# A change to a kernel

A Trainium2 kernel in raw Bass. Each change is traced through the code before it is run; then its result is given, and at the end why.

## The inputs

From the reference program:

~~~python
D_MODEL = 1024
BATCH = 1
SEQ = 512
DEPTH = 1
PLE_DIM = 256
EPS = 1e-6
GM_WIDTH = 512
GM_GROUPS = 8
GM_CHUNK = 128
HG_HEADS = 4
HG_KEY = 128
HG_VAL = 128
HG_CHUNK = 64
HG_KW = HG_HEADS * HG_KEY
HG_VW = HG_HEADS * HG_VAL
IN_SPLITS = [GM_WIDTH, GM_WIDTH, HG_KW, HG_KW, HG_VW, HG_VW, D_MODEL, D_MODEL]
IN_COLS = sum(IN_SPLITS)
N_GROUPS = 4
EXP_PER_GROUP = 8
N_EXPERTS = N_GROUPS * EXP_PER_GROUP
TOP_K = 2
D_EXPERT = 512
MOE_BLOCK = 128
CHUNK = 64
Q_BLOCK = 128
SB_HEADS = 8
SB_HEAD_DIM = 64
SB_WIDTH = SB_HEADS * SB_HEAD_DIM
GLA_HEADS = 4
GLA_KEY_WIDTH = D_MODEL // 2
GLA_VALUE_WIDTH = D_MODEL
GLA_DK = GLA_KEY_WIDTH // GLA_HEADS
GLA_DV = GLA_VALUE_WIDTH // GLA_HEADS
GLA_GATE_RANK = 16
GLA_GATE_TAU = 16.0
D_FF = 4 * D_MODEL
SPLIT_SIZES = (SB_WIDTH, SB_WIDTH, SB_WIDTH,
               GLA_KEY_WIDTH, GLA_KEY_WIDTH, GLA_VALUE_WIDTH, GLA_VALUE_WIDTH, GLA_GATE_RANK,
               D_MODEL, D_MODEL)
_drawn_inputs = setup_inputs
def setup_inputs(seed=0):
    out = dict(first_inputs(seed))
    for name, value in second_inputs(seed + 1).items():
        if name != "x":
            out[name + "_2"] = value
    return out
def setup_inputs(seed=0):
    import zlib
    import numpy as np
    out = dict(_drawn_inputs(seed))
    spreads = {}
    factors = {'gm_ln_g': 8.0,
     'gm_ln_b': 27.722,
     'hg_lb_param': 4.399,
     'g_ple': 5.382,
     'norm_mix_2': 3.531,
     'b_gate_up_2': 3.983,
     'gla_norm_2': 21.502,
     'norm_mlp_2': 10.646,
     'norm_final_2': 8.046}
    for name, (base, spread) in spreads.items():
        noise = np.random.default_rng([zlib.crc32(name.encode()), seed]).standard_normal(out[name].shape)
        drawn = base * np.exp(spread * noise) if base else spread * noise
        out[name] = __import__('jax').numpy.asarray(drawn.astype(out[name].dtype))
    for name, factor in factors.items():
        out[name] = (out[name] * factor).astype(out[name].dtype)
    return out
~~~

## The kernel

This version passes the check below. Parts that the changes do not touch are left out, as marked.

~~~python
from contextlib import ExitStack
import concourse.bass as bass
from concourse import mybir
ALU = mybir.AluOpType
ACT = mybir.ActivationFunctionType
F32 = mybir.dt.float32
F32R = mybir.dt.float32r
I32 = mybir.dt.int32
AX = mybir.AxisListType
ds = bass.ds
P = 128
EPS = 1e-6
HUGE = 3.0e38
class Gemm:
    def __init__(self, after, units, chunks, taker, ktiles=4):
        self.taker, self.after = taker, after
# ... lines 17 to 22 left out
class Chain:
    def __init__(self, eng, sem):
        self.eng, self.sem, self.n = eng, sem, 0
# ... lines 26 to 29 left out
    def settle(self):
        self.eng.wait_ge(self.sem, self.n if self.turn is None else self.turn * self.per + self.n)
# ... lines 32 to 37 left out
def two_blocks(nc, A, out):
    T, D = A["x"].shape[1:]
    NT, KT = T // P, D // P
# ... lines 41 to 51 left out
    SBH, SBD = 8, 64
# ... lines 53 to 84 left out
    for _ in range(HALVES):
# ... lines 86 to 90 left out
    with ctx:
# ... lines 92 to 96 left out
        def sem(name):
            return ctx.enter_context(nc.semaphore(name))
# ... lines 99 to 108 left out
        ident = small("ident", [P, P])
# ... lines 110 to 148 left out
        act_lo = at("act_lo", 21, [P, KT, T], F32R)
# ... lines 150 to 154 left out
        xn_at = {n: at(f"xn_{n}", page, [P, NT, D]) for n, page in xn_at.items()}
        xn_at.update({n: xn_at[2] for n in (3, 4, 5)})
        gain = at("gain", F + 48, [P, D])
        gain_4 = at("gain_4", F + 44, [P, D])
# ... lines 159 to 164 left out
        ga_fm = at("ga_fm", F + 24, [P, KT, T])
        gb_fm = at("gb_fm", F + 32, [P, KT, T])
# ... lines 167 to 183 left out
        xn_hi = at("xn_hi", 21, [P, NT, D], F32R)
        xn_lo = at("xn_lo", 41, [P, NT, D], F32R)
        xgT = at("xgT", 13, [P, KT, P])
        sel = at("sel", 15, [P, NT, P], F32R)
# ... lines 188 to 190 left out
        xg_first = at("xg_first", F + 48, [P, D])
        xg_next = at("xg_next", 35, [P, D])
        y_hi_sb = at("y_hi_sb", F + 48, [P, D], F32R)
        y_lo_sb = at("y_lo_sb", 19, [P, D], F32R)
# ... lines 195 to 199 left out
        route_f = at("route_f", 33, [P, KT, ROUTED])
        routed_T = at("routed_T", 13, [P, KT, T])
# ... lines 202 to 228 left out
        gain_2 = at("gain_2", F + 0, [P, D])
        xg_tm = at("xg_tm", F + 8, [P, NT, D])
        pg_stage = at("pg_stage", F + 4, [P, 4, 512])
        ple_tm = at("ple_tm", F + 16, [P, NT, D])
        sg_t = [at(f"sg_t{j}", F + 24 + j, [P, 512]) for j in range(4)]
        sq_tm = at("sq_tm", F + 28, [P, NT, D])
        ple_stage = at("ple_stage", 29, [P, PD // P, D])
# ... lines 236 to 238 left out
        ple_hi = at("ple_hi", 37, [P, PD // P, D], F32R)
        ple_lo = at("ple_lo", 49, [P, PD // P, D], F32R)
# ... lines 241 to 243 left out
        gv_tm = at("gv_tm", F + 12, [P, NT, D])
# ... lines 245 to 251 left out
        low_f = at("low_f", F + 20, [P, KT, P])
        low_hi = at("low_hi", F + 22, [P, KT, P], F32R)
        low_lo = at("low_lo", F + 24, [P, KT, P], F32R)
# ... lines 255 to 266 left out
        go_all = at("go", F + 20, [P, KT, T])
        go = [go_all[:, (n + KT // 2) % KT, :] for n in range(KT)]
# ... lines 269 to 271 left out
        gs_fm = at("gs_fm", F + 12, [P, KT, T])
        gg_fm = at("gg_fm", F + 4, [P, KT, T])
        mix_hi = at("mix_hi", F + 20, [P, KT, T], F32R)
        mix_lo = at("mix_lo", F + 28, [P, KT, T], F32R)
# ... lines 276 to 280 left out
        bank = [ctx.enter_context(nc.psum_tensor(f"bank{b}", [P, 512], F32)) for b in range(8)]
        gb, mb = bank[:4], bank[4:]
# ... lines 283 to 309 left out
        AT_YO = AT_MERGED + KT
        AT_YG = AT_YO + NH
        AT_MIX = AT_YG + KT
        merged = sem("merged")
        route_in, logits_done = sem("route_in"), sem("logits_done")
        r_expd = sem("r_expd")
        r_shift, r_pool = sem("r_shift"), sem("r_pool")
        picked, ranked, routed = sem("picked"), sem("ranked"), sem("routed")
        xn_hi_done, xn_lo_done = sem("xn_hi_done"), sem("xn_lo_done")
# ... lines 319 to 324 stand in the diff
        y_hi_out, y_lo_out = sem("y_hi_out"), sem("y_lo_out")
        spread_done, moe_added = sem("spread_done"), sem("moe_added")
        extra_in = sem("extra_in")
        ring_in = [sem(f"ring_in{j}") for j in range(6)]
# ... lines 329 to 364 left out
        SB_STEPS = NT * (SBH // 2)
        def sb_spare(n):
            return mb[1 if n % NT == 2 else 3][:, 3 * P:4 * P]
        def gla_bank(n):
# ... lines 369 to 382 stand in the diff
        def col(i):
            return slice(i, i + 1) if isinstance(i, int) else ds(i, 1)
        @block.sync
        def _(sp):
            def load_chunk(c, s, w, cols, kc, ktiles=4):
# ... lines 388 to 392 left out
                src = w[kc * 512:kc * 512 + ktiles * P, cols].rearrange("(k p) n -> p k n", p=P)
                sp.dma_start(w_stage[s][:, 0:ktiles, :], src).then_inc(w_loaded[s], 16)
            def load_unit(g, u, w, col):
                for kc in range(g.chunks):
                    c = g.chunk0 + u * g.chunks + kc
                    load_chunk(c, c % 2, w, slice(col, col + 512), kc, g.ktiles)
# ... lines 399 to 407 left out
            def load_gain(n, g):
                if n in (2, 4):
                    dst, done = (gain_2, gain_2_in) if n == 2 else (gain_4, gain_4_in)
                    sp.dma_start(dst[:, :], g.rearrange("(o d) -> o d", o=1).broadcast_to([P, D])).then_inc(done, 16)
                    return
                if n == 5:
                    sp.wait_ge(y_lo, AT_YG + KT)
                elif n:
                    sp.wait_ge(n_xn, NT * (2 if n == 3 else n))
                sp.dma_start(gain[:, :], g.rearrange("(o d) -> o d", o=1).broadcast_to([P, D]))\
# ... lines 418 to 422 left out
            for b, done in ((0, first_rows_in), (1, w_loaded[0])):
                rows = w_in[b * 2 * P:(b + 1) * 2 * P, 512:2 * 512]
                sp.dma_start(w_stage[0][:, 2 * b:2 * b + 2, :], rows.rearrange("(k p) n -> p k n", p=P)).then_inc(done, 16)
            for t in range(1, NT):
                sp.dma_start(x[:, t, :], x_dram[t]).then_inc(x_in[t], 16)
            load_chunk(1, 1, w_in, slice(512, 2 * 512), 1)
# ... lines 429 to 437 left out
            def piece_used(n, j, whole=False):
                if j < 8:
                    sp.wait_ge(up_done, n * 4 + (j // 2 + 1))
                elif j < 10 and not whole:
# ... lines 442 to 444 left out
            def load_piece(j, e0, dst=None, done=None):
# ... lines 446 to 448 left out
                if j < 8:
                    w = A["w1"] if j < 4 else A["w3"]
                    rows = w[0, ds(e, 1), :, :].rearrange("e (p k) n -> p (e k) n", k=KT)[:, 4 * h:4 * h + 4, :]
                else:
                    rows = A["w2"][0, ds(e, 1), :, :].rearrange("e (p k) n -> p (e k) n", k=4)[:, 2 * h:2 * h + 2, :]
                dst, done = (ring[j], ring_in[j // 2]) if dst is None else (dst, done)
                sp.dma_start(dst[:, :, :].rearrange("p k n -> p (k n)"), rows.rearrange("p k n -> p (k n)"))\
                    .then_inc(done, 16)
            sp.wait_ge(y_lo, AT_MERGED + KT)
# ... lines 458 to 490 left out
            load_chunk(g_pg.chunk0, 0, A["w_pg"][0], slice(0, 512), 0)
# ... lines 492 to 504 left out
            sp.dma_start(pg_stage[:, :, :], A["w_pg"][0, 512:D, 0:512].rearrange("(k p) n -> p k n", p=P))\
# ... lines 506 to 522 left out
            for s in range(2):
                sp.wait_ge(gates_stored[s], 16 * KT)
            sp.wait_ge(gl_o, KT)
            for gates, half, done in ((gs_fm, gates_dram[0:KT], sb_gate_in),
                                      (gg_fm, gates_dram[KT:2 * KT], gla_gate_in)):
                sp.dma_start(gates[:, :, :], half.rearrange("k p t -> p k t")).then_inc(done, 16)
# ... lines 529 to 541 left out
        def _(pool):
# ... lines 543 to 545 left out
            own.did(pool.memset(ident[:, :], 0.0))
# ... lines 547 to 551 left out
            pool.affine_select(out=ident[:, :], in_=ident[:, :], compare_op=ALU.not_equal, fill=1.0,
# ... lines 553 to 663 left out
        def _(act):
# ... lines 665 to 681 left out
            def sum_squares(n, t):
                own.did(act.activation(xn_at[n][:, t, :], x[:, t, :], ACT.Square, accum_out=ssq[:, t:t + 1]))
                own.settle()
                act.activation(rstd[:, t:t + 1], ssq[:, t:t + 1], ACT.Sqrt, bias=eps_col[:, 0:1],
                               scale=1.0 / D).then_inc(n_sd, 1)
# ... lines 687 to 708 left out
            def first_high(b, done):
                act.wait_ge(done, 16)
# ... lines 711 to 743 left out
            for u, (dst, func) in enumerate(((f_fm, ACT.Sigmoid), (q_fm, ACT.Silu),
# ... lines 745 to 751 left out
                prev = (dst, func)
# ... lines 753 to 781 left out
            for t in range(NT):
                scores_out(t)
                if t == 1:
                    evac_unit(g_ga.chunk1 - 1, lambda j: act.activation(ga_fm[:, 4 + j, :], gb[j][:, :], ACT.Sigmoid))
# ... lines 786 to 793 left out
            evac_unit(g_gb.chunk1 - 1, lambda j: act.activation(gb_fm[:, 4 + j, :], gb[j][:, :], ACT.Sigmoid))
# ... lines 795 to 818 left out
            def half_square(u, t, sums):
                half = slice(u * 512, (u + 1) * 512)
                return act.activation(squared[t % 3][:, :], x[:, t, half], ACT.Square, scale=float(D) ** -0.5,
# ... lines 822 to 834 left out
            def row_high(t):
                act.activation(xn_hi[:, t, :], xn_at[1][:, t, :], ACT.Copy).then_inc(xn_hi_done, 1)
# ... lines 837 to 847 left out
            root(2)
            routed_out(0)
            row_high(0)
            root(3)
# ... lines 852 to 859 stand in the diff
            act.wait_ge(r_shift, 2)
            act.activation(r_d[:, :], r_top[1][:, :], ACT.Exp).then_inc(r_expd, 1)
# ... lines 862 to 873 stand in the diff
                                       ACT.Copy).then_inc(rows_out, 1)
                def embedding_high():
                    for b in range(2):
                        act.wait_ge(p_turned, b + 1)
                        act.activation(pT_hi[:, b, :], mb[b][:, :], ACT.Copy).then_inc(p_hi, 1)
                    act.activation(ple_hi[:, :, :], ple_stage[:, :, :], ACT.Copy).then_inc(p_hi, 1)
                def pair(i, first=False, last=False):
                    n = pair_number(i, r)
                    if last and r is None:
                        embedding_high()
                    act.wait_ge(up_done, n * 4 + 2)
                    if first and r is None:
# ... lines 886 to 890 left out
                    if not last:
                        rows(n + 1)
                    if first:
                        act.wait_ge(valued, 1 if r is None else r + 1)
                    for b in range(2):
                        act.wait_ge(down_done, n * 3 + (b + 2))
                        act.sem_inc(wait_carrier, 1)
                        act.activation(y_hi_sb[:, b * 512:(b + 1) * 512], gb[1 + b][:, :], ACT.Copy,
                                       scale=slot_gate[:, col(i)]).then_inc(y_hi_out, 1)
                rows(pair_number(0, r), first=True)
                pair(0, first=True)
# ... lines 902 to 906 left out
            with act.If(fullest > SLOTS):
                with act.Fori(1, ROUNDS) as r:
                    with act.If(fullest > r * SLOTS):
                        experts_act(r)
                        act.wait_ge(moe_added, r * (8 * PAIRS) + 8 * PAIRS)
                        act.sem_inc(wait_carrier, 1)
            def embedding_out(i):
                u, j = divmod(i, 4)
                act.wait_ge(ple_tiles, i + 1)
                act.activation(ple_tm[:, j, u * 512:(u + 1) * 512], gb[j][:, :], ACT.Copy).then_inc(out_act, 1)
# ... lines 917 to 935 left out
            for t in range(NT):
                act.activation(sq_tm[:, t, :], x[:, t, :], ACT.Square, scale=float(D) ** -0.5,
                               accum_out=ssq[:, t:t + 1]).then_inc(n_sd, 1)
            act.activation(table_col[:, :], one_col[:, :], ACT.Sigmoid)
            def gate_rows(u, j, before):
# ... lines 941 to 943 left out
                act.activation(sg_t[j][:, :], gb[j][:, :], ACT.Sigmoid, scale=rstd[:, j:j + 1]).then_inc(out_act, 1)
            def row_squares(rows, u, t, sums, junk):
                half = slice(u * 512, (u + 1) * 512)
                return act.activation(junk[:, t, half], rows[:, t, half], ACT.Square, scale=float(D) ** -0.5,
# ... lines 948 to 1000 left out
            unit(g_gv.chunk0, lambda j: act.activation(gv_tm[:, j, 0:512], gb[j][:, :], ACT.Copy))
            unit(g_gv.chunk0 + 2, lambda j: act.activation(gv_tm[:, j, 512:D], gb[j][:, :], ACT.Copy))
# ... lines 1003 to 1012 left out
            def key_tile(j):
                act.wait_ge(pe_tiles, 4 * (g_qk.chunk0 + 3) + j + 1)
                act.activation(sbk[:, j, :], gb[j][:, :], ACT.Copy).then_inc(out_act, 1)
            def gla_out(h, j):
                act.wait_ge(pe_tiles, h * 8 + (4 * (g_gla.chunk0 + 1) + j + 1))
                act.activation(g_all[:, 4 * h + j, :], gb[j][:, :], ACT.Copy).then_inc(out_act, 1)
# ... lines 1019 to 1058 left out
            def gate_unit(u):
                for j in range(4):
# ... lines 1061 to 1064 left out
                    act.activation(gate_out[n % 2][:, :], gb[j][:, :], ACT.Sigmoid).then_inc(out_act, 1)
# ... lines 1066 to 1099 left out
            for u in range(2):
# ... lines 1101 to 1104 left out
                for k in range(4 * u, 4 * u + 4):
                    act.wait_ge(yg_done, k + 1)
                    act.activation(act_hi[:, (k + 4) % KT, :], go[k], ACT.Copy).then_inc(y_hi, 1)
# ... lines 1108 to 1120 left out
            def relu_unit(h, u, chunk):
                for j in range(4):
# ... lines 1123 to 1126 left out
                    act.activation(relu_t[j][:, :], gb[j][:, :], ACT.Relu).then_inc(out_act, 1)
# ... lines 1128 to 1151 left out
        def _(dve):
# ... lines 1153 to 1169 left out
            def scale_rows(n, t):
# ... lines 1171 to 1176 left out
                dst = x if n == 3 else xn_at[n]
# ... lines 1178 to 1214 left out
            def first_low(b):
                half = slice(2 * b, 2 * b + 2)
# ... lines 1217 to 1326 left out
            def gate_tile(dst, k, j):
                return dve.tensor_tensor(dst[:, k, :], dst[:, k, :], gb[j][:, :], ALU.mult).then_inc(out_dve, 1)
# ... lines 1329 to 1355 left out
            def add_tile(u, j, width=512):
                xt = x[:, j, u * 512:(u + 1) * 512]
                return dve.tensor_tensor(xt, xt, gb[j][:, :], ALU.add)
# ... lines 1359 to 1364 left out
            def row_low(t):
                dve.wait_ge(xn_hi_done, t + 1)
                rest(xn_lo[:, t, :], xn_at[1][:, t, :], xn_hi[:, t, :]).then_inc(xn_lo_done, 1)
# ... lines 1368 to 1370 left out
            scale_rows(1, 0)
            scale_rows(1, 1)
            output_row(2, 7)
            scale_rows(1, 2)
# ... lines 1375 to 1381 stand in the diff
            dve.wait_ge(r_pool, 1)
            grp = logits[:, :, 0:NG]
            def per_token(v, n):
                return v.rearrange("p (t o) -> p t o", o=1).broadcast_to([P, NT, n])
# ... lines 1386 to 1402 left out
            for n in range(2):
                did(dve.tensor_reduce(r_top[n][:, :], r_sel[:, :, :], AX.X, ALU.max))
                first_of_max(r_pick[n], r_sel[:, :, :], r_top[n][:, :], NE, r_tmp[:, :, :])
                if n == 0:
                    did(dve.scalar_tensor_tensor(r_sel[:, :, :], r_pick[0], -HUGE, r_sel[:, :, :],
# ... lines 1408 to 1414 stand in the diff
            own.did(dve.tensor_tensor(r_rank[:, :, :], ranks, first_place[:, :].rearrange("p (o e) -> p o e", o=1)
                                      .broadcast_to([P, NT, NE]), ALU.add))
            own.settle()
            did(dve.tensor_scalar(r_hi[:, :, :], r_hi[:, :, :], SLOTS.bit_length() - 1, None, ALU.arith_shift_right))
# ... lines 1419 to 1423 left out
            def over_pair(dst):
                did(dve.tensor_reduce(dst[:, :, :].rearrange("p n e -> p (n e)"),
# ... lines 1426 to 1444 left out
            def make_sel(i, n):
                def place(c):
                    return place_in[:, c, col(i)]
                if not isinstance(n, int) or n:
                    dve.wait_ge(rows_in, n * 2)
                for t in range(NT):
                    dve.tensor_scalar(sel[:, t, :], iota_place[:, :], place(t), None, ALU.is_equal).then_inc(sel_made, 1)
                    dve.wait_ge(sel_made, n * 8 + 2 * t + 1)
                    dve.scalar_tensor_tensor(sel[:, t, :], iota_place[:, :], place(NT + t), sel[:, t, :].bitcast(F32),
                                             ALU.is_equal, ALU.add).then_inc(sel_made, 1)
            def add_spread(n, u, t, half, bank):
                dve.wait_ge(spread_done, n * 8 + (u + 1))
                xt = x[:, t, half * 512:(half + 1) * 512]
                dve.tensor_tensor(xt, xt, bank[:, :], ALU.add).then_inc(moe_added, 1)
            def experts_dve(r):
                if r is not None:
                    for places in (r_place[:, :], place_in[:, :, :]):
# ... lines 1462 to 1472 stand in the diff
                    dve.tensor_scalar(place_1h[:, n, :], iota_place[:, :], r_place[:, n:n + 1], None, ALU.is_equal)\
                        .then_inc(placed, 1)
                dve.scalar_tensor_tensor(pair_token[:, :, :], pair_gate[:, :, :], 0.0,
                                         token_col[:, :].rearrange("p (n o) -> p n o", n=1)
                                         .broadcast_to([P, 2 * NT, PAIRS]), ALU.not_equal, ALU.mult)\
                    .then_inc(placed, 1)
                def gate_up_product(n):
# ... lines 1480 to 1482 left out
                    dve.tensor_tensor(by_column, by_column, mb[3][:, :].rearrange("s (q k) -> s k q", k=4), ALU.mult)\
                        .then_inc(gated_done, 1)
# ... lines 1485 to 1488 left out
                def gatedT_copy(n):
                    dve.wait_ge(gated_turned, n + 1)
                    dve.tensor_copy(gatedT[:, :, :], gb[0][:, :].rearrange("p (k t) -> p k t", k=4))\
                        .then_inc(gatedT_out, 1)
                def outputs_low(i, n):
                    for b in range(2):
                        dve.wait_ge(y_hi_out, n * 2 + (b + 1))
                        half = slice(b * 512, (b + 1) * 512)
                        dve.scalar_tensor_tensor(y_lo_sb[:, half], gb[1 + b][:, :], slot_gate[:, col(i)],
                                                 y_hi_sb[:, half].bitcast(F32), ALU.mult, ALU.subtract)\
                            .then_inc(y_lo_out, 1)
                def pair(i, first=False):
                    n = pair_number(i, r)
                    make_sel(i + 1, n + 1)
                    gate_up_product(n)
                    if first:
# ... lines 1505 to 1518 stand in the diff
                    dve.wait_ge(p_hi, 3)
                    for b in range(2):
                        rest(pT_lo[:, b, :], mb[b][:, :], pT_hi[:, b, :]).then_inc(p_lo, 1)
                    rest(ple_lo[:, :, :], ple_stage[:, :, :], ple_hi[:, :, :]).then_inc(p_lo, 1)
                def last_pair():
                    i = PAIRS - 1
                    n = pair_number(i, r)
                    if r is None:
                        embedding_low()
# ... lines 1528 to 1534 stand in the diff
                    outputs_low(i, n)
                    dve.wait_ge(moe_added, n * 8)
                    for u, (t, half, bank) in enumerate(FINAL):
                        add_spread(n, u, t, half, bank)
                pair(0, first=True)
# ... lines 1540 to 1544 left out
            with dve.If(fullest > SLOTS):
                with dve.Fori(1, ROUNDS) as r:
                    with dve.If(fullest > r * SLOTS):
                        dve.wait_ge(moe_added, r * (8 * PAIRS))
                        experts_dve(r)
                        dve.wait_ge(moe_added, r * (8 * PAIRS) + 8 * PAIRS)
# ... lines 1551 to 1560 left out
            dve.wait_ge(moe_added, 8 * PAIRS)
# ... lines 1562 to 1574 left out
            def embed(u, j):
                half = slice(u * 512, (u + 1) * 512)
# ... lines 1577 to 1580 left out
            def final_gain(u, j):
                half = slice(u * 512, (u + 1) * 512)
# ... lines 1583 to 1668 left out
            for n in range(SB_STEPS):
# ... lines 1670 to 1681 left out
                elif t == 2:
# ... lines 1683 to 1685 left out
            def copy_scores(n):
                for t in range(NT):
                    dve.wait_ge(gl_mm, NT * n + t + 1)
                    mask = (level_mask[:, n, :] if n < LEVELS else ident[:, :].bitcast(I32))
# ... lines 1690 to 1695 left out
            def distances(n):
                b0, b1, mid = halves(la_sum, 1 << n)
                e0, e1, _ = halves(gl_e, 1 << n)
# ... lines 1699 to 1755 left out
            def gla_low(k):
                dve.wait_ge(y_hi, AT_YG + k + 1)
                rest(act_lo[:, (k + 4) % KT, :], go[k], act_hi[:, (k + 4) % KT, :]).then_inc(y_lo, 1)
# ... lines 1759 to 1794 left out
            def hidden_unit(h, u):
# ... lines 1796 to 1800 left out
                for j in range(4):
# ... lines 1802 to 1804 left out
                    dst = [hidden[:, ds(u * 4 + j, 1), :].rearrange("p o t -> p (o t)") for hidden in (hid_lo, hid_hi)]
                    rest(dst[0], relu_sq[j][:, :], dst[1]).then_inc(hid_lo_done, 1)
# ... lines 1807 to 1827 left out
        def _(pe):
            def tile_passes(g, chunk, tile, s, kc, j, fm, a_hi=act_hi, a_lo=act_lo, base=(0, 4, 8, 12),
# ... lines 1830 to 1838 left out
                cols = slice(j * P, (j + 1) * P)
# ... lines 1840 to 1869 left out
            def turn(dst, src, rows=P):
                return pe.transpose(dst, src, ident[0:rows, 0:rows])
# ... lines 1872 to 1880 left out
            def first_norm_and_product(g):
                def first(j):
# ... lines 1883 to 1885 left out
                first(0)
                turn_rows(0, 1)
                turn_rows(0, 2)
                first(1)
                turn_rows(0, 3)
                first(2)
                first(3)
# ... lines 1893 to 1917 left out
            def half_split(count):
                return lambda kc, j: j == 0 and pe.wait_ge(y_lo, count + 4 * (kc + 1))
# ... lines 1920 to 1922 left out
            for _ in range(12):
                pe.matmul(gb[3][:, 0:P], ident[:, :], ident[:, :], start=True, stop=True, skip_group_check=True)
# ... lines 1925 to 1936 left out
            for j in range(NH):
                pe.matmul(mb[j][:, :].rearrange("p (c t) -> p c t", t=P), group_sel[:, j * P:(j + 1) * P], every_chunk,
                          start=True, stop=False, skip_group_check=True)
            pe.wait_ge(v_normed, NT)
            for j in range(NH):
                for t in range(NT):
                    cols = slice(t * P, (t + 1) * P)
                    for q in range(2):
                        g = 2 * j + q
                        ins = pe.matmul(mb[j][q * GD:(q + 1) * GD, cols], v_tm[:, t, g * GD:(g + 1) * GD],
                                        w_spT[:, g, :], start=False, stop=True, skip_group_check=True)
# ... lines 1948 to 1951 left out
            for t in range(NT):
                cols = slice(t * P, (t + 1) * P)
                if t >= 2:
                    pe.wait_ge(hg_att_out, 3 * (t - 1))
                for h in range(NH):
                    ins = pe.matmul(mb[2 * (t % 2)][:, h * P:(h + 1) * P], f_fm[:, h, cols], q_fm[:, h, cols],
                                    start=True, stop=True, skip_group_check=True)
                ins.then_inc(hg_att, 1)
                for h in range(NH):
                    ins = pe.matmul(mb[2 * (t % 2) + 1][0:HC, h * P:(h + 1) * P], kend_fm[:, h, t * P:t * P + HC],
                                    q_fm[:, h, cols], start=True, stop=True, skip_group_check=True)
# ... lines 1963 to 1970 left out
            def tile_states():
                pe.wait_ge(kend_done, NT)
                for t in range(NT - 1):
                    for h in range(NH):
                        cols = slice(h * P, (h + 1) * P)
                        ins = pe.matmul(mb[t][:, cols], kend_tm[:, t, cols], i_tm[:, t, cols], start=True, stop=True,
                                        skip_group_check=True)
# ... lines 1978 to 1986 left out
            for h in range(NH):
                for t in range(NT):
                    cols = slice(t * P, (t + 1) * P)
                    ins = pe.matmul(mb[h][:, cols], i_tm[:, t, h * P:(h + 1) * P], attT[:, t, h, :], start=True,
                                    stop=(t == 0), skip_group_check=True)
                    if t:
                        ins = pe.matmul(mb[h][:, cols], s_hg[:, t - 1, h, :], q_fm[:, h, cols], start=False, stop=True,
                                        skip_group_check=True)
                ins.then_inc(hg_o, 1)
            pe.wait_ge(y_lo, NH)
            def head_squares(kc, j):
                if j == 1 and not squared:
                    squared.append(1)
                    pe.wait_ge(hg_sq, NH)
                    for h in range(NH):
                        ins = pe.matmul(mb[0][32 * h:32 * h + 32, :], ones[:, 0:32], sq_fm[:, h, :], start=True,
                                        stop=True, skip_group_check=True)
# ... lines 2004 to 2021 left out
            def logits_of(t):
                for k in range(KT):
                    if k % 4 == 0:
                        pe.wait_ge(n_hi, turned_before(1) + 2 * t + k // 4 + 1)
                    ins = pe.matmul(gb[1][:, t * ROUTED:(t + 1) * ROUTED], routed_T[:, k, t * P:(t + 1) * P],
                                    route_f[:, k, :], start=(k == 0), stop=(k == KT - 1), skip_group_check=True)
                return ins
            pe.wait_ge(route_in, 32)
            for t in range(1, NT):
# ... lines 2031 to 2037 stand in the diff
            for back in range(NT):
                ins = pe.matmul(mb[2][:, back * NE:NT * NE], (ones if back else earlier)[:, 0:P],
                                any_flat[:, 0:(NT - back) * NE], start=(back == 0), stop=(back == NT - 1),
                                skip_group_check=True)
# ... lines 2042 to 2045 left out
            for _ in range(7):
                pe.matmul(gb[0][:, 0:P], ident[:, :], ident[:, :], start=True, stop=True, skip_group_check=True)
            def experts_pe(r):
                def gather(n, first=False):
                    if not first:
                        pe.wait_ge(rows_out, n * 2)
                    elif r is not None:
                        pe.wait_ge(moe_added, n * 8)
# ... lines 2054 to 2073 stand in the diff
                            for part in (xn_hi, xn_lo):
# ... lines 2075 to 2082 stand in the diff
                            ins = turn(mb[b][:, k * P:(k + 1) * P], xg[:, (4 * b + k) * P:(4 * b + k + 1) * P])
                        ins.then_inc(rows_turned, 1)
                def spread(n, t, half, bank):
                    half = slice(half * 512, (half + 1) * 512)
                    for part in (y_hi_sb, y_lo_sb):
                        ins = pe.matmul(bank[:, :], selT[:, t * P:(t + 1) * P], part[:, half],
                                        start=(part is y_hi_sb), stop=(part is y_lo_sb))
                    ins.then_inc(spread_done, 1)
# ... lines 2091 to 2093 left out
                def piece_in(n, k, ahead):
                    if k >= EXTRA // 2 or (isinstance(n, int) and n == 0):
                        pe.wait_ge(ring_in[k], n * 32 + 32)
                    elif ahead:
# ... lines 2098 to 2100 left out
                def gate_table():
                    pe.wait_ge(placed, 2 * NT + 1 if r is None else r * (2 * NT + 1) + 2 * NT + 1)
                    for c in range(2 * NT):
                        ins = pe.matmul(gb[1][:, 0:PAIRS], place_1h[:, c, :], pair_gate[:, c, :], start=(c == 0),
                                        stop=(c == 2 * NT - 1), skip_group_check=True)
                    for t in range(NT):
                        for c in (t, NT + t):
                            ins = pe.matmul(gb[1][:, (1 + t) * PAIRS:(2 + t) * PAIRS], place_1h[:, c, :],
                                            pair_token[:, c, :], start=(c == t), stop=(c == NT + t),
                                            skip_group_check=True)
                    ins.then_inc(tabled, 1)
                def up(n, first=False, ahead=False):
                    if not isinstance(n, int) or n > 1:
                        pe.wait_ge(moe_added, n * 8 - 8)
                    for w, dst in ((0, mb[2]), (1, mb[3])):
                        if not isinstance(n, int) or n:
                            pe.wait_ge(gated_done, n)
# ... lines 2118 to 2123 stand in the diff
                                    mine = slice(q * SLOTS, (q + 1) * SLOTS)
                                    from_extra = ahead and 2 * w + kh < EXTRA // 2
                                    weights = (extra if from_extra else ring)[4 * w + 2 * kh + q]
                                    ins = pe.matmul(dst[mine, :], xgT[:, 4 * kh + k, mine], weights[:, k, :],
                                                    start=(kh == 0 and k == 0), stop=(kh == 1 and k == 3),
                                                    skip_group_check=True)
                            ins.then_inc(up_done, 1)
                def turn_gated(n):
                    pe.wait_ge(gated_done, n + 1)
                    for k in range(4):
                        ins = turn(gb[0][:, k * P:(k + 1) * P], gated[:, k * P:(k + 1) * P])
                    ins.then_inc(gated_turned, 1)
                def down_matmul(n, k, nh, q):
                    mine = slice(q * SLOTS, (q + 1) * SLOTS)
                    return pe.matmul(gb[1 + nh][mine, :], gatedT[:, k, mine],
                                     ring[8 + 2 * (k // 2) + q][:, 2 * (k % 2) + nh, :], start=(k == 0),
# ... lines 2140 to 2165 stand in the diff
                            for nh in range(2):
                                for q in range(2):
                                    ins = down_matmul(n, k, nh, q)
                                if k == 3:
                                    ins.then_inc(down_done, 1)
                        if kh == 0:
# ... lines 2172 to 2178 left out
                def last_pair():
                    n = pair_number(PAIRS - 1, r)
                    pe.wait_ge(rows_out, n * 2 + 2)
                    if r is None:
                        turn_embedding()
                    up(n)
                    output_cut(n - 1)
                    if r is None:
                        pe.wait_ge(p_lo, 2)
# ... lines 2188 to 2197 stand in the diff
                    for kh in range(2):
                        piece_in(n, 4 + kh, False)
                    pe.wait_ge(moe_added, n * 8 - 6)
                    for nh in range(2):
# ... lines 2202 to 2205 left out
                    pe.wait_ge(selT_out, n * 4 + 4)
                    pe.wait_ge(moe_added, n * 8)
                    for u, (t, half, bank) in enumerate(FINAL):
                        if u % NT == 0:
# ... lines 2210 to 2216 stand in the diff
                with pe.Fori(2 if r is None else 1, PAIRS - 1) as i:
                    pair(i)
                last_pair()
            counts = []
            experts_pe(None)
            fullest = counts[0]
            with pe.If(fullest > SLOTS):
                with pe.Fori(1, ROUNDS) as r:
                    with pe.If(fullest > r * SLOTS):
                        experts_pe(r)
                        pe.wait_ge(moe_added, r * (8 * PAIRS) + 8 * PAIRS)
                        pe.sem_inc(wait_carrier, 1)
            def embedding_tile(i):
# ... lines 2230 to 2232 left out
                else:
                    pe.wait_ge(moe_added, 8 * (PAIRS - 1) + bank_added[j])
                cols, half = slice(j * P, (j + 1) * P), slice(u * 512, (u + 1) * 512)
                for k in range(PD // P):
                    for n, (left, right) in enumerate(((pT_hi, ple_hi), (pT_hi, ple_lo), (pT_lo, ple_hi))):
                        ins = pe.matmul(gb[j][:, :], left[:, k, cols], right[:, k, half], start=(k == 0 and n == 0),
# ... lines 2239 to 2266 left out
            for k in range(KT):
                for n, (left, right) in enumerate(((low_hi, act_hi), (low_hi, act_lo), (low_lo, act_hi))):
                    ins = pe.matmul(mb[0][:, :], left[:, k, :], right[:, k, :], start=(k == 0 and n == 0),
                                    stop=(k == KT - 1 and n == 2))
# ... lines 2271 to 2276 left out
            def scores(n):
# ... lines 2278 to 2286 left out
                for q in range(2):
                    rows = slice(q * SBD, (q + 1) * SBD)
                    pe.matmul(mb[q][:, 0:(t + 1) * P], sbq[rows, h, t * P:(t + 1) * P], sbk[rows, h, 0:(t + 1) * P],
# ... lines 2290 to 2297 left out
            def outputs(n):
# ... lines 2299 to 2304 left out
                for b in range(t + 1):
                    for q in range(2):
                        head = h * P + q * SBD
                        ins = pe.matmul(sb_spare(n)[q * SBD:(q + 1) * SBD, :], sbv[:, b, head:head + SBD],
                                        sb_wT[q][:, b, :], start=(b == 0), stop=(b == t), skip_group_check=True)
# ... lines 2310 to 2328 left out
            def gates_tiles(first, count):
                for i in range(first, first + count):
# ... lines 2331 to 2334 left out
            for n in range(LEVELS + 1):
                if n < LEVELS:
                    pe.wait_ge(gl_prod, 2 * n + 2)
                for t in range(NT):
                    cols = slice(t * P, (t + 1) * P)
                    if n:
                        pe.wait_ge(gl_copied, NT * (n - 1) + t + 1)
                    for h in range(NH):
                        left, right = (gl_qk, gl_qk) if n < LEVELS else (gk_fm, gq_fm)
                        ins = pe.matmul(mb[t][:, h * P:(h + 1) * P], left[:, h, cols], right[:, h, cols],
                                        start=True, stop=True, skip_group_check=True)
# ... lines 2346 to 2353 left out
            for t in range(NT - 1):
# ... lines 2355 to 2357 left out
                for h in range(NH):
                    ins = pe.matmul(mb[2 * (t % 2) + h // 2][:, (h % 2) * DV:(h % 2 + 1) * DV],
                                    gkend_tm[:, t, h * P:(h + 1) * P], gv_tm[:, t, h * DV:(h + 1) * DV],
                                    start=True, stop=True, skip_group_check=True)
# ... lines 2362 to 2364 left out
            def squares(h):
                pe.wait_ge(gl_sq, 2 * h + 2)
                for v in range(2):
                    ins = pe.matmul(mb[2][32 * h:32 * h + 32, :], ones[:, 0:32], gsq[h % 2][:, v, :],
                                    start=(v == 0), stop=(v == 1), skip_group_check=True)
                ins.then_inc(gl_ss, 1)
            for n in range(KT):
# ... lines 2372 to 2374 left out
                for t in range(NT):
                    cols = slice(t * P, (t + 1) * P)
                    vals = slice((n % 2) * P, (n % 2 + 1) * P)
                    ins = pe.matmul(gla_bank(n)[:, cols], gv_tm[:, t, n * P:(n + 1) * P], g_att[:, t, h, :], start=True,
                                    stop=(t == 0), skip_group_check=True)
                    if t:
                        ins = pe.matmul(gla_bank(n)[:, cols], s_gla[t - 1][:, h, vals], gq_fm[:, h, cols], start=False,
                                        stop=True, skip_group_check=True)
# ... lines 2383 to 2423 left out
~~~

## The check

Each version is built for the chip and then run in the instruction-level simulator with its race detector on. The run must end, and the outputs must be finite and agree with the reference within bounds. A version can fail by a data race, a semaphore race, a deadlock, NaN or inf, wrong values, a read of memory that it has not written, or a refusal by the build. The simulator fills memory that was never written with NaN and refuses most reads of bytes that still belong to an earlier tile.

## Change 1, to the kernel above

~~~diff
--- before.py
+++ after.py
@@ -319,6 +319,7 @@
         placed, tabled, valued, next_round = sem("placed"), sem("tabled"), sem("valued"), sem("next_round")
         sel_made, selT_out = sem("sel_made"), sem("selT_out")
         rows_in, xg_out, rows_turned, rows_out = sem("rows_in"), sem("xg_out"), sem("rows_turned"), sem("rows_out")
+        rows_right, xg_right = sem("rows_right"), sem("xg_right")
         up_done, down_done = sem("up_done"), sem("down_done")
         silu_done, gated_done = sem("silu_done"), sem("gated_done")
         gated_turned, gatedT_out = sem("gated_turned"), sem("gatedT_out")
@@ -369,14 +370,16 @@
             return mb[(0, 1, 3)[n % 3]]
         def pair_number(i, r):
             return i if r is None else i + r * PAIRS
-        def spread_bank(u):
-            return (gb[1], gb[2], gb[3], mb[2], mb[3], gb[0], gb[3], mb[2])[u]
+        def spread_bank(u, r):
+            if r is None:
+                return (gb[1], gb[2], gb[3], mb[0], mb[1], mb[2], mb[3], gb[3])[u]
+            return (gb[1], gb[2], gb[3], mb[2], mb[3])[u if u < 5 else u - 3]
         def xg_of(n, r):
             return xg_first if r is not None or isinstance(n, int) and n < 2 else xg_next
         def by_row(xg):
             return xg[:, :].rearrange("s (k q) -> s q k", k=KT)
         def last_bank(u):
-            return (gb[1], gb[2], mb[0], mb[1], mb[2], mb[3], mb[0], mb[1])[u]
+            return (gb[1], gb[2], mb[0], mb[1], mb[2], mb[3], mb[0], gb[3])[u]
         FINAL = ((0, 0, gb[0]), (1, 0, gb[3]), (2, 0, gb[1]), (3, 0, mb[0]),
                  (0, 1, gb[2]), (1, 1, mb[1]), (2, 1, mb[2]), (3, 1, mb[3]))
         bank_added = [next(k + 1 for k, (_, _, b) in enumerate(FINAL) if b is gb[j]) for j in range(4)]
@@ -852,8 +855,8 @@
             routed_out(1)
             row_high(1)
             routed_out(2)
+            row_high(2)
             routed_out(3)
-            row_high(2)
             row_high(3)
             act.wait_ge(r_shift, 1)
             act.activation(r_exp[:, :, :], r_grp[:, :, :], ACT.Exp).then_inc(r_expd, 1)
@@ -862,12 +865,14 @@
             def experts_act(r):
                 def rows(n, first=False):
                     xg_by_row = by_row(xg_of(n, r))
-                    for b in range(1 if first else 2):
+                    for b in range(2):
                         act.wait_ge(rows_in, n * 2 + (b + 1))
                         if r is not None and not first and b == 0:
                             act.wait_ge(spread_done, n * 8 - 8)
-                        act.activation(xg_by_row[:, b * (P // 2):(b + 1) * (P // 2), :],
-                                       mb[b][:, :].rearrange("s (q k) -> s q k", k=KT), ACT.Copy).then_inc(xg_out, 1)
+                        count = P // 4 if first and b else P // 2
+                        act.activation(xg_by_row[:, b * (P // 2):b * (P // 2) + count, :],
+                                       mb[b][:, 0:count * KT].rearrange("s (q k) -> s q k", k=KT), ACT.Copy)\
+                            .then_inc(xg_out, 1)
                     for b in range(2):
                         act.wait_ge(rows_turned, n * 2 + (b + 1))
                         act.activation(xgT[:, 4 * b:4 * b + 4, :], mb[b][:, :].rearrange("p (k t) -> p k t", k=4),
@@ -1375,7 +1380,8 @@
             output_row(3, 8)
             row_low(0)
             scale_rows(1, 3)
-            row_low(1)
+            for t in range(1, NT):
+                row_low(t)
             dve.wait_ge(logits_done, 1)
             own.did(dve.tensor_copy(logits[:, :, :], gb[1][:, 0:NT * ROUTED].rearrange("p (t e) -> p t e", t=NT)))
             own.settle()
@@ -1408,7 +1414,6 @@
                                                  ALU.mult, ALU.add))
             dve.tensor_tensor(r_any[:, :, :], r_pick[0], r_pick[1], ALU.add).then_inc(picked, 1)
             dve.tensor_tensor(r_top[1][:, :], r_top[1][:, :], r_top[0][:, :], ALU.subtract).then_inc(r_shift, 1)
-            row_low(2)
             dve.wait_ge(ranked, 1)
             ranks = mb[2][:, 0:NT * NE].rearrange("p (t e) -> p t e", t=NT)
             own.did(dve.tensor_copy(r_hi[:, :, :], ranks))
@@ -1462,11 +1467,9 @@
                         dve.tensor_scalar(places, places, -float(FAR), None, ALU.add).then_inc(next_round, 1)
                     dve.wait_ge(next_round, r * 2)
                 make_sel(0, pair_number(0, r))
-                if r is None:
-                    row_low(3)
-                dve.wait_ge(rows_in, 2 * pair_number(0, r) + 2)
-                dve.tensor_copy(by_row(xg_first)[:, P // 2:P, :], mb[1][:, :].rearrange("s (q k) -> s q k", k=KT))\
-                    .then_inc(xg_out, 1)
+                dve.wait_ge(rows_right, 1 if r is None else r + 1)
+                dve.tensor_copy(by_row(xg_first)[:, 3 * P // 4:P, :],
+                                gb[2][:, 0:256].rearrange("s (q k) -> s q k", k=KT)).then_inc(xg_right, 1)
                 if r is None:
                     gate_columns()
                 for n in range(2 * NT):
@@ -1505,14 +1508,16 @@
                         dve.wait_ge(tabled, 1 if r is None else r + 1)
                         dve.tensor_copy(slot_tables[:, :, :], gb[1][:, 0:(1 + NT) * PAIRS]
                                         .rearrange("p (v i) -> p v i", i=PAIRS)).then_inc(valued, 1)
-                    gatedT_copy(n)
                     if first:
+                        gatedT_copy(n)
                         dve.wait_ge(valued, 1 if r is None else r + 1)
                     else:
                         if not isinstance(n, int) or n > 1:
                             dve.wait_ge(moe_added, n * 8 - 8)
                         for u in range(2 * NT):
-                            add_spread(n - 1, u, u // 2, u % 2, spread_bank(u))
+                            if u == 5:
+                                gatedT_copy(n)
+                            add_spread(n - 1, u, u // 2, u % 2, spread_bank(u, r))
                     make_selT(i)
                     outputs_low(i, n)
                 def embedding_low():
@@ -1528,7 +1533,7 @@
                     gate_up_product(n)
                     dve.wait_ge(moe_added, n * 8 - 8)
                     for u in range(2 * NT):
-                        if u == 5:
+                        if u == 3:
                             gatedT_copy(n)
                         add_spread(n - 1, u, u // 2, u % 2, last_bank(u))
                     make_selT(i)
@@ -2031,7 +2036,7 @@
                 turn_rows(1, t)
                 logits_of(t - 1)
             logits_of(NT - 1).then_inc(logits_done, 1)
-            for _ in range(20):
+            for _ in range(26):
                 pe.matmul(gb[0][:, 0:P], ident[:, :], ident[:, :], start=True, stop=True, skip_group_check=True)
             pe.wait_ge(picked, 1)
             any_flat = r_any[:, :, :].rearrange("p t e -> p (t e)")
@@ -2054,20 +2059,24 @@
                     def rows(part, t, b):
                         return pe.matmul(mb[b][:, :], sel[:, t, :], part[:, t, b * 512:(b + 1) * 512],
                                          start=(part is xn_hi and t == 0), stop=(part is xn_lo and t == NT - 1))
+                    def first_rows(part, t, dst, cols):
+                        return pe.matmul(dst, sel[:, t, :], part[:, t, cols], start=(part is xn_hi and t == 0),
+                                         stop=(part is xn_lo and t == NT - 1))
                     if first:
+                        first_parts = ((mb[0][:, :], slice(0, 512), rows_in), (mb[1][:, 0:256], slice(512, 768), rows_in),
+                                       (gb[2][:, 0:256], slice(768, D), rows_right))
                         for t in range(NT):
                             pe.wait_ge(sel_made, n * 8 + 2 * t + 2)
                             if r is None:
                                 pe.wait_ge(xn_hi_done, t + 1)
-                            for b in range(2):
-                                rows(xn_hi, t, b)
-                        for t in range(NT):
-                            if r is None:
-                                pe.wait_ge(xn_lo_done, t + 1)
-                            for b in range(2):
-                                ins = rows(xn_lo, t, b)
-                                if t == NT - 1:
-                                    ins.then_inc(rows_in, 1)
+                            for dst, cols, _ in first_parts:
+                                first_rows(xn_hi, t, dst, cols)
+                        if r is None:
+                            pe.wait_ge(xn_lo_done, NT)
+                        for dst, cols, done in first_parts:
+                            for t in range(NT):
+                                ins = first_rows(xn_lo, t, dst, cols)
+                            ins.then_inc(done, 1)
                     else:
                         pe.wait_ge(sel_made, n * 8 + 8)
                         for b in range(2):
@@ -2075,8 +2084,13 @@
                                 for t in range(NT):
                                     ins = rows(part, t, b)
                             ins.then_inc(rows_in, 1)
-                def turn_gathered(n):
+                def turn_gathered(n, first=False):
                     xg = xg_of(n, r)
+                    if first:
+                        for _ in range(3):
+                            pe.matmul(gb[0][:, 0:P], ident[:, :], ident[:, :], start=True, stop=True,
+                                      skip_group_check=True)
+                        pe.wait_ge(xg_right, 1 if r is None else r + 1)
                     pe.wait_ge(xg_out, n * 2 + 2)
                     for b in range(2):
                         for k in range(4):
@@ -2118,6 +2132,8 @@
                         if first and r is None and w:
                             pe.wait_ge(routed, 1)
                         for kh in range(2):
+                            if w == 0:
+                                pe.wait_ge(rows_out, n * 2 + (kh + 1))
                             piece_in(n, 2 * w + kh, ahead)
                             for k in range(4):
                                 for q in range(2):
@@ -2140,26 +2156,27 @@
                                      stop=(k == 3), skip_group_check=True)
                 def pair(i, first=False, ahead=False):
                     n = pair_number(i, r)
-                    pe.wait_ge(rows_out, n * 2 + 2)
                     up(n, first, ahead)
                     if first:
                         gate_table()
                     gather(n + 1)
-                    turn_gated(n)
                     if not first:
                         output_cut(n - 1)
                         for u in range(2 * NT):
-                            if u == 5:
-                                pe.wait_ge(gatedT_out, n + 1)
-                            elif u >= 6:
-                                pe.wait_ge(moe_added, n * 8 + (u - 11))
-                            spread(n - 1, u // 2, u % 2, spread_bank(u))
+                            if r is None and u in (3, 4):
+                                pe.wait_ge(xg_out, n * 2 + u)
+                            elif u == (5 if r is None else 3):
+                                pe.wait_ge(gated_done, n + 1)
+                            elif u == 7 or r is not None and u > 4:
+                                pe.wait_ge(moe_added, n * 8 + ((3 if r is None else u - 2) - 8))
+                            spread(n - 1, u // 2, u % 2, spread_bank(u, r))
+                    turn_gated(n)
+                    if not first:
+                        pe.wait_ge(moe_added, n * 8 - 3)
                     turn_gathered(n + 1)
                     if first:
                         pe.wait_ge(valued, 1 if r is None else r + 1)
                     pe.wait_ge(gatedT_out, n + 1)
-                    if not first:
-                        pe.wait_ge(moe_added, n * 8 - 6)
                     for kh in range(2):
                         piece_in(n, 4 + kh, ahead)
                         for k in (2 * kh, 2 * kh + 1):
@@ -2188,10 +2205,11 @@
                     for u in range(2 * NT):
                         if u == 4:
                             pe.wait_ge(gated_done, n + 1)
-                        elif u >= 6:
-                            pe.wait_ge(moe_added, n * 8 + (u - 11))
+                        elif u == 5:
+                            turn_gated(n)
+                        elif u == 6:
+                            pe.wait_ge(moe_added, n * 8 - 5)
                         spread(n - 1, u // 2, u % 2, last_bank(u))
-                    turn_gated(n)
                     if r is None:
                         counts.append(pe.value_load(most[0:1, 0:1], min_val=0, max_val=T))
                     pe.wait_ge(gatedT_out, n + 1)
@@ -2210,7 +2228,7 @@
                             pe.wait_ge(y_lo_out, n * 2 + half + 1)
                         spread(n, t, half, bank)
                 gather(pair_number(0, r), first=True)
-                turn_gathered(pair_number(0, r))
+                turn_gathered(pair_number(0, r), first=True)
                 pair(0, first=True)
                 if r is None:
                     pair(1, ahead=True)
~~~

### Trace

1. Hunks in order.
- New semaphores `rows_right`, `xg_right`.
- `spread_bank(u, r)`: with r None gb1, gb2, gb3, mb0, mb1, mb2, mb3, gb3; otherwise gb1, gb2, gb3, mb2, mb3, gb3, mb2, mb3. `last_bank(7)` becomes gb3.
- ACT: `row_high(2)` precedes `routed_out(3)`; `rows` copies both halves in the first pair, the second one 256 columns wide.
- DVE: all `row_low` calls precede `logits_done`; the two later ones go.
- DVE: the first right-hand copy is q 96..127 from `gb[2][:, 0:256]`, increments `xg_right`.
- DVE: `gatedT_copy` moves to u == 5 in `pair`, to u == 3 in `last_pair`.
- PE: 26 warm-up matmuls; first gather in three parts; three dummies and an `xg_right` wait in the first `turn_gathered`; `rows_out` waits inside `up`; `turn_gated` after the spreads, or at u == 5 in `last_pair`; new spread waits.

2. First gather, shapes. The parts are columns 0..511 in mb0, 512..767 in mb1 and 768..1023 in gb2. With KT = 8 these are q 0..63, 64..95 and 96..127. ACT uses `count` 64 then 32, reading `0:count * KT` = 512 then 256 columns. DVE writes `3 * P // 4:P` = 96..127 from 256 columns. All 128 q are covered once.

3. Does every bank get a proper accumulation? `first_rows` starts at `part is xn_hi and t == 0` and stops at xn_lo, t = 3. Three groups are open together, but in three banks, so no zero region is shared (the Trainium skill's PSUM page gives the region as one bank by the quadrants written). The low part loops dst outside t, so `done` goes up once per bank: `rows_in` by 2, `rows_right` by 1. ACT reads mb0 while PE writes mb1, and mb1 while PE writes gb2: distinct banks.

4. Can `sel` be overwritten while the gb2 matmuls read it? `make_sel(1, 1)` waits only `rows_in >= 2`, which is met before the gb2 part ends. But DVE has passed `dve.wait_ge(rows_right, ...)` earlier in its own stream, so the gb2 part is over.

5. Are `xn_lo` rows 2 and 3 legal to write early? They are at pages 45..48, whose earlier owner is not fully printed. Rows 0 and 1 were already written after `output_row(3, 8)`, the last output addition, and the logits use `routed_T` and `route_f`, at 13 and 33. `row_low(3)` waits `xn_hi_done >= 4`; ACT reaches `row_high(3)` after `routed_out(3)`, fed by PE turning row 3, which needs from DVE nothing later than the earlier `scale_rows(1, 3)`. No cycle. `xn_hi` row 2 overlays `act_lo` k 4, 5; `root(3)` comes earlier in ACT order and stands on the last output row, so the product is over as far as the printed lines show. PE waits `xn_lo_done, NT`, which four calls supply.

6. gb2 before the first gather: its former reader is the DVE output addition, earlier in the DVE stream than the `sel_made` increments PE waits on. In later rounds `pe.wait_ge(moe_added, n * 8)` covers all final additions, gb0 (target of the three dummies) included.

7. `xg_right` counts: one per round, waited as 1 or r + 1. Rounds run contiguously since `fullest > r * SLOTS` is monotone. `xg_out` now gets 2 per pair from ACT alone; the wait n * 2 + 2 fits.

8. `up`: removing the front wait leaves `rows_out >= 2n + 1` before kh 0 and 2n + 2 before kh 1 for w = 0. kh 0 reads `xgT[:, 0:4]`, the ACT copy of b = 0; kh 1 reads 4..7. w = 1 comes after both. `last_pair` keeps its own wait.

9. Middle pair, r None, n = 3. `up(3)` waits `moe_added >= 16`: all additions for pair 1, including its last in gb3. `gather(4)` fills mb0, mb1. Spreads of pair 2: u 0, 1, 2 to gb1, gb2, gb3. u 3 into mb0 waits `xg_out >= 9`, that is 4 * 2 + 1, ACT's read of mb0 for gather 4. u 4 waits 10, for mb1. u 5 into mb2 waits `gated_done >= 4`, after which SiLU and product have read mb2 and mb3; u 6 is mb3. u 7 into gb3 waits `moe_added >= 19`: additions 0, 1, 2 of pair 2, the third being gb3. Closed.

10. Does ACT's copy wait for something behind those spreads? With r None the `spread_done` wait is absent, and `rows(n + 1)` follows SiLU. With r set, ACT waits `spread_done >= 8n` for gather n + 1, so PE must issue all eight spreads without `xg_out`; the `xg_out` waits are under `r is None`. Closed.

11. Order of DVE against PE. DVE adds u 0..4, then `gatedT_copy(n)` waits `gated_turned >= n + 1`, given by PE after all eight spreads. PE's largest demand before that is, r None, three additions; r set, u 5, 6, 7 want 3, 4 and 5 additions. Bank reuse there: u 5 is gb3 (third addition), u 6 mb2 (fourth), u 7 mb3 (fifth). All five precede the copy, so no cycle. u 3 waits `gated_done`, and u 4 follows it.

12. After `turn_gated`, PE waits `moe_added >= 8n - 3`, five additions, hence mb0 and mb1 (u 3, 4) are read before `turn_gathered` rewrites them, and gb1, gb2 before the down matmuls. The removed `n * 8 - 6` wait is implied. `gated` and gb0: `gatedT_out >= n` was waited in the previous pair, and DVE rewrites `gated` only after its copy of pair n, behind the turn. `gatedT` is rewritten after `gated_turned`, which PE raises after the previous down matmuls; the Trainium skill's TensorE page says matmuls complete in program order.

13. n = 1 has integer n: no earlier additions exist; u 7 waits 3, fine. n = 0 skips spreads, and its `gatedT_copy` stays before `valued`; PE turns right after `gather(1)`. PE in pair 0 then waits `valued`, whose DVE copy comes from `tabled`, issued earlier. Closed.

14. `last_pair`: spreads gb1, gb2, mb0, mb1, then `gated_done`, mb2, then `turn_gated`, mb3, then `moe_added >= 8n - 5` (mb0 added third), mb0, then gb3. DVE adds three, then copies gatedT: PE turns before wanting the third addition, and wants nothing more until down's 8n - 6. gb3 was last used by pair n - 2's u 7 with r None (u 5 with r set), awaited by `up(n)`. mb0, mb1 after the embedding: `p_lo >= 2` follows both DVE reads. `FINAL` into gb3 follows `moe_added, n * 8`. No cycle.

15. `y_hi_sb` shares F + 48 with `xg_first`. In r None, pair 1 gathers into `xg_next`, and `y_hi` of pair 0 is written after `down_done`, behind the turning of gather 1. In later rounds ACT's `spread_done` wait stays, and the DVE quarter is written after the full `moe_added` wait. The two writers touch disjoint q.

16. Would `make_selT` or lines 2172-2178 use gb3 or mb0? They are left out. `selT` appears to come from `slot_tables`, and DVE still makes it after all eight additions. This is the residual uncertainty, with unseen page owners from step 5.

17. Weighing: each reused bank has a matching count, and both wait orders run through. The riskiest access is the mb0/mb1 spread amid gather n + 1, closed by `pe.wait_ge(xg_out, n * 2 + u)` before and `pe.wait_ge(moe_added, n * 8 - 3)` after. The forecast is a pass.

Verdict before the run: it passes the check (chance of passing: 86 in 100).

### Result

The version passed the check.

## Why change 1 passed

A near version failed with a data race:

~~~text
RaceCondition: Single-core race (core 0)
WRITE(xg_first_140) without proper synchronization with prior op READ(xg_first_140) which is PE instruction #1650, but this WRITE is only synchronized with PE instructions through #1649.
Prior Instruction I-6591 :  PE Matmult wait:S[xg_out]>=2 out=[dt.float32@bank4_set:[[512, 128], [1, 128]]] in=[dt.float32@ident_50_set:[[128, 128], [1, 128]], dt.float32@xg_first_140_set:[[1024, 128], [1, 128]]] start_tensor_calc=True stop_tensor_calc=True is_transpose=True tile_size=(128, 128) tile_position=(0, 0) 
[cut]
~~~

From that version to this one (the hunks that bear on the fault; 2 others are left out):

~~~diff
--- before.py
+++ after.py
@@ -866,11 +866,12 @@
                 def rows(n, first=False):
                     xg_by_row = by_row(xg_of(n, r))
-                    for b in range(1 if first else 2):
+                    for b in range(2):
                         act.wait_ge(rows_in, n * 2 + (b + 1))
                         if r is not None and not first and b == 0:
                             act.wait_ge(spread_done, n * 8 - 8)
-                        act.activation(xg_by_row[:, b * (P // 2):(b + 1) * (P // 2), :],
-                                       mb[b][:, :].rearrange("s (q k) -> s q k", k=KT), ACT.Copy)\
-                            .then_inc(xg_out, 2 if first else 1)
+                        count = P // 4 if first and b else P // 2
+                        act.activation(xg_by_row[:, b * (P // 2):b * (P // 2) + count, :],
+                                       mb[b][:, 0:count * KT].rearrange("s (q k) -> s q k", k=KT), ACT.Copy)\
+                            .then_inc(xg_out, 1)
                     for b in range(2):
                         act.wait_ge(rows_turned, n * 2 + (b + 1))
@@ -1467,7 +1468,7 @@
                     dve.wait_ge(next_round, r * 2)
                 make_sel(0, pair_number(0, r))
-                dve.wait_ge(rows_in, 2 * pair_number(0, r) + 2)
-                dve.tensor_copy(by_row(xg_first)[:, P // 2:P, :], mb[1][:, :].rearrange("s (q k) -> s q k", k=KT))\
-                    .then_inc(xg_second, 1)
+                dve.wait_ge(rows_right, 1 if r is None else r + 1)
+                dve.tensor_copy(by_row(xg_first)[:, 3 * P // 4:P, :],
+                                gb[2][:, 0:256].rearrange("s (q k) -> s q k", k=KT)).then_inc(xg_right, 1)
                 if r is None:
                     gate_columns()
@@ -2081,14 +2087,11 @@
                 def turn_gathered(n, first=False):
                     xg = xg_of(n, r)
+                    if first:
+                        for _ in range(3):
+                            pe.matmul(gb[0][:, 0:P], ident[:, :], ident[:, :], start=True, stop=True,
+                                      skip_group_check=True)
+                        pe.wait_ge(xg_right, 1 if r is None else r + 1)
+                    pe.wait_ge(xg_out, n * 2 + 2)
                     for b in range(2):
-                        if not first:
-                            pe.wait_ge(xg_out, n * 2 + (b + 1))
-                        elif b == 0:
-                            pe.wait_ge(xg_out, n * 2 + 2)
-                        else:
-                            for _ in range(2):
-                                pe.matmul(gb[0][:, 0:P], ident[:, :], ident[:, :], start=True, stop=True,
-                                          skip_group_check=True)
-                            pe.wait_ge(xg_second, 1 if r is None else r + 1)
                         for k in range(4):
                             ins = turn(mb[b][:, k * P:(k + 1) * P], xg[:, (4 * b + k) * P:(4 * b + k + 1) * P])
~~~

The easiest place to break is the first turn of `xg_first`, whose columns have two writers. `by_row` rearranges `"s (k q) -> s q k"`, so row q of block k lies at column 128k + q. Each `turn` reads 128 contiguous columns: one k, all 128 values of q. Even the first transpose needs both the ACT part, q 0..95, and the DVE part, q 96..127. Here `pe.wait_ge(xg_right, ...)` and `pe.wait_ge(xg_out, n * 2 + 2)` both precede the loop over b. The rule comes from the code: every writer must be ordered before the first read of its bytes; here that is done by waiting on each writer's increment.

The near version split the copies by q (ACT 0..63, DVE 64..127) but split the waits by b. At b == 0 it waited only `xg_out`; `xg_second` came at b == 1, after four transposes had read the DVE half. The message fits: I-6591 is a PE transpose with `wait:S[xg_out]>=2`, reading 128 contiguous columns of `xg_first` into bank4, which is `mb[0]`. The writer is cut from the message; it is likely the DVE copy, which had waited on `rows_in` and so knew PE only up to the gather matmuls, through #1649. An early transpose would take stale columns. What a chip does was not run.

The trace in hindsight. The forecast was right. Steps 2, 3, 7 and 11 to 14 carried it: coverage of q, separate banks, `xg_right` at one per round, and the addition counts. Step 15 has one false statement: it says that with r None pair 1 gathers into `xg_next`, but `xg_of` returns `xg_first` for an integer n below 2, so gathers 0 and 1 both use `xg_first` and `xg_next` starts at gather 2. The step's conclusion still holds by its other reason, that `y_hi` of pair 0 is written after `down_done`, behind the turning of gather 1. Recounted: 16, 9, 4 and 19 at n = 3, and five additions behind `n * 8 - 3`. The gap is that no step noted that each `turn` reads all q, so both writers must finish before b = 0; the last step named the mb0/mb1 spreads as riskiest instead. Step 5 rested partly on left-out page owners and step 16 on left-out lines and a guess about `selT`. The pass settles both doubts for the simulator only.

To carry over. When a copy into a buffer is split between two engines along one index of a rearranged view, work out which columns the first reader takes in the plain layout, and check that it waits for both writers before that first read.
